# Start-up of the first projection: splitting the first weight chunk in two halves and interleaving it with the token transposes' evacuation

A Trainium2 kernel in raw Bass, reviewed for correctness before it was run.

## The reference

~~~python
import jax, jax.numpy as jnp
from jax import lax
import numpy as np
D_MODEL = 2048
BATCH = 1
SEQ = 256
DEPTH = 1
CHUNK = 64
EPS = 1e-6
A_HEADS = 8
A_DK = 128
A_DV = 128
A_CONV = 4
A_QK = A_HEADS * A_DK
A_V = A_HEADS * A_DV
B_HEADS = 4
B_DK = 128
B_DV = 256
B_GATE_RANK = 16
B_GATE_NORM = 16.0
B_QK = B_HEADS * B_DK
B_V = B_HEADS * B_DV
N_GROUPS = 4
EXP_PER_GROUP = 8
N_EXPERTS = N_GROUPS * EXP_PER_GROUP
TOPK_IN_GROUP = 2
D_FF_EXPERT = 512
ROW_BLOCK = 128
IN_SPLITS = (A_QK, A_QK, A_V, A_V, A_HEADS, A_HEADS,
             B_QK, B_QK, B_V, B_V, B_GATE_RANK, D_MODEL, D_MODEL)
IN_COLS = 2 * A_QK + 2 * A_V + 2 * A_HEADS + 2 * B_QK + 2 * B_V + B_GATE_RANK + 2 * D_MODEL
kernel_name = "hybrid_gdn_gla_hiermoe_block"
def _rmsnorm(x, w):
    xf = x.astype(jnp.float32)
    y = xf * lax.rsqrt(jnp.mean(xf * xf, axis=-1, keepdims=True) + EPS)
    return (y * w.astype(jnp.float32)).astype(x.dtype)
def _l2norm(x):
    xf = x.astype(jnp.float32)
    return xf * lax.rsqrt(jnp.sum(xf * xf, axis=-1, keepdims=True) + EPS)
def _split_cols(z):
    idx, acc = [], 0
    for s in IN_SPLITS[:-1]:
        acc += s
        idx.append(acc)
    return jnp.split(z, idx, axis=-1)
def _heads(t, n):
    b, s, _ = t.shape
    return t.reshape(b, s, n, -1).transpose(0, 2, 1, 3)
def _causal_depthwise_conv(x, w):
    k, c = w.shape
    return lax.conv_general_dilated(
        x, w[:, None, :].astype(x.dtype), window_strides=(1,), padding=[(k - 1, 0)],
        dimension_numbers=("NWC", "WIO", "NWC"), feature_group_count=c)
def _gated_delta_rule(q, k, v, beta, g):
    bsz, nh, s, dk = q.shape
    dv = v.shape[-1]
    n, c = s // CHUNK, CHUNK
    f32 = jnp.float32
    q = q.astype(f32).reshape(bsz, nh, n, c, dk) * (dk ** -0.5)
    k = k.astype(f32).reshape(bsz, nh, n, c, dk)
    v = v.astype(f32).reshape(bsz, nh, n, c, dv)
    beta = beta.astype(f32).reshape(bsz, nh, n, c)
    gc = jnp.cumsum(g.astype(f32).reshape(bsz, nh, n, c), axis=-1)
    causal = jnp.tril(jnp.ones((c, c), bool))
    strict = jnp.tril(jnp.ones((c, c), bool), -1)
    decay = jnp.exp(jnp.where(causal, gc[..., :, None] - gc[..., None, :], -jnp.inf))
    kb = k * beta[..., None]
    a_strict = jnp.where(strict, jnp.einsum("bhnid,bhnjd->bhnij", kb, k) * decay, 0.0)
    eye = jnp.eye(c, dtype=f32)
    t_mat = lax.linalg.triangular_solve(eye + a_strict, jnp.broadcast_to(eye, a_strict.shape),
                                        left_side=True, lower=True)
    u = jnp.einsum("bhnij,bhnjd->bhnid", t_mat, v * beta[..., None])
    w = jnp.einsum("bhnij,bhnjd->bhnid", t_mat, kb * jnp.exp(gc)[..., None])
    qk = jnp.einsum("bhnid,bhnjd->bhnij", q, k) * decay
    q_dec = q * jnp.exp(gc)[..., None]
    g_last = gc[..., -1]
    k_dec = k * jnp.exp(g_last[..., None] - gc)[..., None]
    def step(state, xs):
        u_n, w_n, qk_n, qd_n, kd_n, gl_n = xs
        v_new = u_n - jnp.einsum("bhid,bhde->bhie", w_n, state)
        o = jnp.einsum("bhid,bhde->bhie", qd_n, state) + jnp.einsum("bhij,bhje->bhie", qk_n, v_new)
        state = state * jnp.exp(gl_n)[..., None, None] + jnp.einsum("bhid,bhie->bhde", kd_n, v_new)
        return state, o
    xs = tuple(jnp.moveaxis(t, 2, 0) for t in (u, w, qk, q_dec, k_dec, g_last))
    _, o = lax.scan(step, jnp.zeros((bsz, nh, dk, dv), f32), xs)
    return jnp.moveaxis(o, 0, 2).reshape(bsz, nh, s, dv)
def _gla_chunked(q, k, v, gk):
    bsz, nh, s, dk = q.shape
    dv = v.shape[-1]
    n, c = s // CHUNK, CHUNK
    f32 = jnp.float32
    def chunks(t, d):
        return jnp.moveaxis(t.astype(f32).reshape(bsz, nh, n, c, d), 2, 0)
    qs = chunks(q, dk) * (dk ** -0.5)
    ks = chunks(k, dk)
    vs = chunks(v, dv)
    bs = jnp.cumsum(chunks(gk, dk), axis=-2)
    causal = jnp.tril(jnp.ones((c, c), bool))[:, :, None]
    def step(state, xs):
        q_n, k_n, v_n, b_n = xs
        dmat = jnp.exp(jnp.where(causal, b_n[..., :, None, :] - b_n[..., None, :, :], -jnp.inf))
        attn = jnp.sum(q_n[..., :, None, :] * k_n[..., None, :, :] * dmat, axis=-1)
        o = jnp.einsum("bhij,bhje->bhie", attn, v_n) + jnp.einsum("bhid,bhde->bhie", q_n * jnp.exp(b_n), state)
        b_last = b_n[..., -1, :]
        state = state * jnp.exp(b_last)[..., None] + jnp.einsum(
            "bhid,bhie->bhde", k_n * jnp.exp(b_last[..., None, :] - b_n), v_n)
        return state, o
    _, o = lax.scan(step, jnp.zeros((bsz, nh, dk, dv), f32), (qs, ks, vs, bs))
    return jnp.moveaxis(o, 0, 2).reshape(bsz, nh, s, dv)
def _hier_moe(h, w_rg, b_rg, w_re, b_re, w1, w3, w2):
    bsz, s, d = h.shape
    t = bsz * s
    ht = h.reshape(t, d)
    lg = (ht @ w_rg).astype(jnp.float32) + b_rg.astype(jnp.float32)
    pg = jax.nn.softmax(lg, axis=-1)
    p_top, g_idx = lax.top_k(pg, 1)
    le = jnp.einsum("td,dge->tge", ht, w_re).astype(jnp.float32) + b_re.astype(jnp.float32)
    le_sel = jnp.take_along_axis(le, jnp.broadcast_to(g_idx[:, :, None], (t, 1, EXP_PER_GROUP)), axis=1)[:, 0]
    l2, e_idx = lax.top_k(le_sel, TOPK_IN_GROUP)
    gate = jax.nn.softmax(l2, axis=-1) * p_top
    expert = g_idx * EXP_PER_GROUP + e_idx
    n_assign = t * TOPK_IN_GROUP
    e_flat = expert.reshape(-1)
    tok_flat = jnp.repeat(jnp.arange(t, dtype=jnp.int32), TOPK_IN_GROUP)
    w_flat = gate.reshape(-1).astype(h.dtype)
    order = jnp.argsort(e_flat)
    e_s, tok_s, w_s = e_flat[order], tok_flat[order], w_flat[order]
    counts = jnp.bincount(e_flat, length=N_EXPERTS)
    start = jnp.cumsum(counts) - counts
    padded = (counts + ROW_BLOCK - 1) // ROW_BLOCK * ROW_BLOCK
    pad_end = jnp.cumsum(padded)
    pad_start = pad_end - padded
    dest = pad_start[e_s] + jnp.arange(n_assign) - start[e_s]
    n_rows = ((n_assign + ROW_BLOCK - 1) // ROW_BLOCK + N_EXPERTS) * ROW_BLOCK
    row_tok = jnp.zeros((n_rows,), jnp.int32).at[dest].set(tok_s)
    row_w = jnp.zeros((n_rows,), h.dtype).at[dest].set(w_s)
    n_blk = n_rows // ROW_BLOCK
    blk_exp = jnp.minimum(jnp.searchsorted(pad_end, jnp.arange(n_blk) * ROW_BLOCK, side="right"),
                          N_EXPERTS - 1)
    xs = ht[row_tok].reshape(n_blk, ROW_BLOCK, d)
    def expert_rows(args):
        xb, e = args
        return (jax.nn.silu(xb @ w1[e]) * (xb @ w3[e])) @ w2[e]
    yb = lax.map(expert_rows, (xs, blk_exp)).reshape(n_rows, d)
    out = jnp.zeros((t, d), h.dtype).at[row_tok].add(yb * row_w[:, None])
    return out.reshape(bsz, s, d)
def _layer(x, norm_mix, w_in, conv_a, a_log, dt_bias, a_norm, w_gk2, b_gk, b_norm,
           w_oa, w_ob, w_out, norm_ffn, w_rg, b_rg, w_re, b_re, w1, w3, w2):
    bsz, s, _ = x.shape
    h = _rmsnorm(x, norm_mix)
    z = h @ w_in
    aq, ak, av, az, abeta, aalpha, bq, bk, bv, bg, blr, mix_a, mix_b = _split_cols(z)
    qkv = jax.nn.silu(_causal_depthwise_conv(jnp.concatenate([aq, ak, av], axis=-1), conv_a))
    aq, ak, av = jnp.split(qkv, [A_QK, 2 * A_QK], axis=-1)
    beta = jax.nn.sigmoid(abeta.astype(jnp.float32)).transpose(0, 2, 1)
    g = (-jnp.exp(a_log.astype(jnp.float32))
         * jax.nn.softplus(aalpha.astype(jnp.float32) + dt_bias.astype(jnp.float32))).transpose(0, 2, 1)
    oa = _gated_delta_rule(_l2norm(_heads(aq, A_HEADS)), _l2norm(_heads(ak, A_HEADS)),
                           _heads(av, A_HEADS), beta, g).astype(x.dtype)
    oa = _rmsnorm(oa.transpose(0, 2, 1, 3), a_norm) * jax.nn.silu(az.reshape(bsz, s, A_HEADS, A_DV))
    ya = oa.reshape(bsz, s, A_V) @ w_oa
    gk = jax.nn.log_sigmoid((blr @ w_gk2 + b_gk).astype(jnp.float32)) / B_GATE_NORM
    ob = _gla_chunked(_heads(bq, B_HEADS), _heads(bk, B_HEADS), _heads(bv, B_HEADS),
                      _heads(gk, B_HEADS)).astype(x.dtype)
    ob = _rmsnorm(ob.transpose(0, 2, 1, 3), b_norm) * jax.nn.silu(bg.reshape(bsz, s, B_HEADS, B_DV))
    yb = ob.reshape(bsz, s, B_V) @ w_ob
    x = x + (jax.nn.sigmoid(mix_a) * ya + jax.nn.sigmoid(mix_b) * yb) @ w_out
    x = x + _hier_moe(_rmsnorm(x, norm_ffn), w_rg, b_rg, w_re, b_re, w1, w3, w2)
    return x
def setup_inputs(seed: int = 0) -> dict:
    key = jax.random.key(seed)
    ks = jax.random.split(key, 24)
    L, D = DEPTH, D_MODEL
    nrm = jax.random.normal
    dt = jnp.exp(jax.random.uniform(ks[4], (L, A_HEADS)) * (jnp.log(0.1) - jnp.log(0.001)) + jnp.log(0.001))
    return {
        "x": nrm(ks[0], (BATCH, SEQ, D), jnp.float32),
        "norm_mix": 1.0 + 0.01 * nrm(ks[1], (L, D)),
        "w_in": nrm(ks[2], (L, D, IN_COLS)) * D ** -0.5,
        "conv_a": nrm(ks[3], (L, A_CONV, 2 * A_QK + A_V)) * A_CONV ** -0.5,
        "a_log": jnp.log(jax.random.uniform(ks[5], (L, A_HEADS), minval=1.0, maxval=16.0)),
        "dt_bias": dt + jnp.log(-jnp.expm1(-dt)),
        "a_norm": 1.0 + 0.01 * nrm(ks[6], (L, A_DV)),
        "w_gk2": nrm(ks[7], (L, B_GATE_RANK, B_QK)) * B_GATE_RANK ** -0.5,
        "b_gk": 0.1 * nrm(ks[8], (L, B_QK)),
        "b_norm": 1.0 + 0.01 * nrm(ks[9], (L, B_DV)),
        "w_oa": nrm(ks[10], (L, A_V, D)) * A_V ** -0.5,
        "w_ob": nrm(ks[11], (L, B_V, D)) * B_V ** -0.5,
        "w_out": nrm(ks[12], (L, D, D)) * D ** -0.5,
        "norm_ffn": 1.0 + 0.01 * nrm(ks[13], (L, D)),
        "w_rg": nrm(ks[14], (L, D, N_GROUPS)) * D ** -0.5,
        "b_rg": 0.01 * nrm(ks[15], (L, N_GROUPS)),
        "w_re": nrm(ks[16], (L, D, N_GROUPS, EXP_PER_GROUP)) * D ** -0.5,
        "b_re": 0.01 * nrm(ks[17], (L, N_GROUPS, EXP_PER_GROUP)),
        "w1": nrm(ks[18], (L, N_EXPERTS, D, D_FF_EXPERT)) * D ** -0.5,
        "w3": nrm(ks[19], (L, N_EXPERTS, D, D_FF_EXPERT)) * D ** -0.5,
        "w2": nrm(ks[20], (L, N_EXPERTS, D_FF_EXPERT, D)) * D_FF_EXPERT ** -0.5,
        "norm_final": 1.0 + 0.01 * nrm(ks[21], (D,)),
    }
def reference(x, norm_mix, w_in, conv_a, a_log, dt_bias, a_norm, w_gk2, b_gk, b_norm,
              w_oa, w_ob, w_out, norm_ffn, w_rg, b_rg, w_re, b_re, w1, w3, w2, norm_final):
    for l in range(DEPTH):
        x = _layer(x, norm_mix[l], w_in[l], conv_a[l], a_log[l], dt_bias[l], a_norm[l], w_gk2[l],
                   b_gk[l], b_norm[l], w_oa[l], w_ob[l], w_out[l], norm_ffn[l], w_rg[l], b_rg[l],
                   w_re[l], b_re[l], w1[l], w3[l], w2[l])
    return _rmsnorm(x, norm_final)
_drawn_inputs = setup_inputs
def setup_inputs(seed=0):
    import zlib
    import numpy as np
    out = dict(_drawn_inputs(seed))
    spreads = {}
    factors = {'norm_mix': 3.005,
     'a_norm': 8.0,
     'b_norm': 4.419,
     'norm_ffn': 3.853,
     'b_rg': 64.0,
     'b_re': 39.336,
     'norm_final': 30.522}
    for name, (base, spread) in spreads.items():
        noise = np.random.default_rng([zlib.crc32(name.encode()), seed]).standard_normal(out[name].shape)
        drawn = base * np.exp(spread * noise) if base else spread * noise
        out[name] = __import__('jax').numpy.asarray(drawn.astype(out[name].dtype))
    for name, factor in factors.items():
        out[name] = (out[name] * factor).astype(out[name].dtype)
    return out
~~~

## The kernel before

This version passed the check below.

Parts that the change does not touch are left out, as marked.

~~~python
from contextlib import ExitStack
import concourse.bass as bass
from concourse import mybir
F32 = mybir.dt.float32
F32R = mybir.dt.float32r
I32 = mybir.dt.int32
ALU = mybir.AluOpType
ACT = mybir.ActivationFunctionType
AX = mybir.AxisListType
P = 128
D = 2048
SEQ = 256
NM = SEQ // P
KT = D // P
CB = 512
NC = D // CB
HT = KT // 2
SLOT = HT * CB
CT = 4
CHUNK = CT * CB
HALF = D // 2
BCH = KT // CT
EPS = 1e-6
A_HEADS, A_D, TAPS = 8, 128, 4
B_HEADS, B_DK, B_DV, RANK = 4, 128, 256, 16
GATE_NORM = 16.0
GH = 4
NG = A_HEADS // GH
GU = GH * NM
QSCALE = float(A_D) ** -0.5
AQ = A_HEADS * A_D
BQK, BV = B_HEADS * B_DK, B_HEADS * B_DV
C_AQ, C_AK, C_AV, C_AZ = 0, AQ, 2 * AQ, 3 * AQ
C_BETA = 4 * AQ
C_BQ = C_BETA + 2 * A_HEADS
C_BK = C_BQ + BQK
C_BV = C_BK + BQK
C_BG = C_BV + BV
C_LR = C_BG + BV
C_MA = C_LR + RANK
C_MB = C_MA + D
NSM = 2 * A_HEADS + RANK
LEVELS = [1 << i for i in range(7)]
GROUPS, EPG = 4, 8
NE = GROUPS * EPG
FF = 512
FT = FF // P
CAP = 64
PAIRS = NE // 2
NEG = -3.0e38
SMALL = 16 * 12
PRE = 2
BLOCKS = ([("gla", i, C_BQ + CB * i) for i in range(6)]
# ... lines 54 to 58 left out
RING_A = 4
NSPLIT = 3
RAW_M = 3
RING_M = 16
MS = CT * CB
PER_PAIR = 24
UNROLL = 2
EARLY_SLOTS = 10
GLA_STEPS = (["small", "cw", "smallT", "blrT", "gc", "gkT", "bqT", "bkT", "lv_eye"]
             + [f"lv{b}" for b in LEVELS] + ["kd", "bS", "bo0", "bo1", "obT0", "obT1"])
GDN_STEPS = (["zqT", "zkT", "zvT", "gcb", "ssq", "ktok", "vtok", "khT", "A", "PT", "Y1"]
             + [f"{w}{b}" for b in LEVELS[1:-1] for w in ("Y", "dU", "dT")]
             + ["Y64", "dU64", "wT", "u0", "S", "v1", "oi", "o", "oaT"])
STEPS = GLA_STEPS + [f"{s}.{g}" for g in range(NG) for s in GDN_STEPS]
FIRST_BLOCKS = 2
SPAN_BLOCKS = [7, 4 + PRE, 1 + NC]
SPANS = [
# ... lines 76 to 96 left out
FILL = fillers()
def build(nc, x, norm_mix, w_in, conv_a, a_log, dt_bias, a_norm, w_gk2, b_gk, b_norm, w_oa, w_ob, w_out,
# ... lines 99 to 109 left out
    with ExitStack() as ctx:
        semaphores = {}
        def sem(name):
            if name not in semaphores:
                semaphores[name] = ctx.enter_context(nc.semaphore(name))
            return semaphores[name]
        FREE = 53200
        ARENA = nc.sbuf_base + (-nc.sbuf_base) % 32
        arena = ctx.enter_context(nc.sbuf_tensor("arena", [P, FREE], F32))
        rounds_i = ctx.enter_context(nc.sbuf_tensor("rounds_i", [P, 2], I32))
# ... lines 120 to 128 left out
        OAB = H1 + KT * SEQ
# ... lines 130 to 133 left out
        RM = at
        MIX = 6 * NM * CB + 12840 + 4 * NM * CB
        RA = RM + MIX
# ... lines 137 to 155 left out
        MASKS = at
# ... lines 157 to 201 left out
        TEMPS = at
        LAST = RM + MIX - 4 * NM * CB
# ... lines 204 to 222 left out
        T_ = names
# ... lines 224 to 272 left out
        MRG = TEMPS + 8192
        tb = arena[:, MRG:MRG + NM * CB].rearrange("p (m n) -> p m n", m=NM)
        tyb = arena[:, MRG + 1024:MRG + 2048].rearrange("p (m n) -> p m n", m=NM)
        psum = ctx.enter_context(nc.psum_tensor("psum", [P, 8 * CB], F32))
# ... lines 277 to 280 left out
        def drained(step):
# ... lines 282 to 285 left out
            if base in ("Y1",) or base[:2] == "dU":
                return "U", g * 7 + (1 if base == "Y1" else LEVELS.index(int(base[2:])) + 1)
            if base[:2] == "dT":
                return "T", g * 6 + LEVELS.index(int(base[2:])) + 1
            if base[:2] == "lv":
                return "attn_tmp", (1 if base == "lv_eye" else LEVELS.index(int(base[2:])) + 2)
            alias = {"small": "small_t", "smallT": "zs", "o": "a_o", "bo0": "b_o", "bo1": "b_o", "obT0": "obT", "obT1": "obT",
                     "ssq": "ssqk", "S": "a_S", "kd": "kdtok", "gc": "gate_cols", "oi": "inter", "gkT": "gkx"}
            n = {"bo1": 2, "obT1": 2, "gc": 2}.get(base, 1)
            return alias.get(base, base), g + n
        def full(step):
            i = STEPS.index(step)
            return f"pair{i % 2}_full", i // 2 + 1
        def wait(eng, what):
            eng.wait_ge(sem(what[0]), what[1])
        U3 = "p (u t) -> p u t"
        def units(t, u=GU):
            return t.rearrange(U3, u=u)
        block = ctx.enter_context(nc.Block())
        CH_MIX = BCH * len(BLOCKS)
        MERGE, at_chunk = [], CH_MIX
        for c in list(range(PRE, NC)) + list(range(PRE)):
            a_at = at_chunk + (BCH if c >= PRE else 0)
            b_at = a_at + A_HEADS // CT
            at_chunk = b_at + A_HEADS // CT
            MERGE.append((c, a_at, b_at, at_chunk))
        CH_MERGE = at_chunk
        CHUNKS = CH_MERGE + BCH * NC
        def chunks_before(i):
            return FIRST_BLOCKS * BCH + sum(len(FILL[s]) for s in STEPS[:i])
        class Splitter:
            def __init__(self, split, evacuate):
                self.x, self.blocks, self.split, self.evacuate = 0, 0, split, evacuate
                split(0)
            def second(self):
                for x in range(1, NSPLIT):
                    self.split(x)
            def follow(self, end):
                while self.x < end:
                    if self.x + NSPLIT < CHUNKS:
                        self.split(self.x + NSPLIT)
                    self.x += 1
                    self.evacuate_to(self.x)
            def evacuate_to(self, end):
                while self.blocks < min(end, CH_MIX) // BCH:
                    self.evacuate(self.blocks)
                    self.blocks += 1
            def before(self, step, most=CHUNKS):
                i = STEPS.index(step)
                end, last = chunks_before(i), chunks_before(i - 1) if i else 0
                self.seen = end
                self.follow(min(end - min(1, end - last), self.x + most))
                if most == CHUNKS:
                    self.evacuate_to(end)
            def rest(self):
                self.follow(self.seen)
        @block.sync
        def _(sp):
            sp.dma_start(xs0[:, 0, :], x_v[:, 0, :]).then_inc(sem("x_in0"), 16)
            sp.dma_start(nmix, norm_mix[0].rearrange("(p k) -> p k", k=KT)).then_inc(sem("nmix_in"), 16)
            sp.dma_start(xs0[:, 1, :], x_v[:, 1, :]).then_inc(sem("x_in1"), 16)
            def load(x, src):
                if x >= RING_A:
                    sp.wait_ge(sem("chunk"), x - RING_A + 1)
                sp.dma_start(ringA[:, x % RING_A, :].rearrange("p (k n) -> p k n", k=CT), src)\
                    .then_inc(sem(f"raw{x % RING_A}"), 16)
            x = 0
            for _, _, c in BLOCKS:
                for h in range(BCH):
                    load(x, win_v[:, h * CT:(h + 1) * CT, c:c + CB])
                    x += 1
            for c, *_ in MERGE:
                if c >= PRE:
                    for h in range(BCH):
                        load(x, win_v[:, h * CT:(h + 1) * CT, C_MB + c * CB:C_MB + (c + 1) * CB])
                        x += 1
                for v in (woa_v, wob_v):
                    for h in range(A_HEADS // CT):
                        load(x, v[:, h * CT:(h + 1) * CT, c * CB:(c + 1) * CB])
                        x += 1
            for c in range(NC):
                if c == 1:
                    wait(sp, ("o_lo", 2))
                    for m in range(NM):
                        sp.dma_start(x1[:, m, :], x_v[:, m, :]).then_inc(sem("x_back"), 16)
                for h, *_ in MERGE:
                    load(x, wout_v[:, h * CT:(h + 1) * CT, c * CB:(c + 1) * CB])
                    x += 1
            assert x == CHUNKS
            def load_pair(pair, n, u, lo, hi, first=False):
                for j in range(lo, hi):
                    part, e = divmod(j, 2)
                    v, q = ((w1_v, w3_v, w2_v)[part // 4], part % 4)
                    slot = (PER_PAIR * u + j) % RING_M
                    if not first:
                        sp.wait_ge(sem("slotM_free"), n * PER_PAIR + (PER_PAIR * u + j + 1))
                    sp.dma_start(ringM[slot], v[bass.ds(pair * 2 + e, 1), :, q * MS:(q + 1) * MS]
                                 .rearrange("a p n -> (a p) n")).then_inc(sem(f"slotM{slot // 2}"), 16)
            wait(sp, ("mT", NC))
            load_pair(0, 0, 0, 0, EARLY_SLOTS, first=True)
            wait(sp, ("chunk", CHUNKS))
            load_pair(0, 0, 0, EARLY_SLOTS, RING_M - 1, first=True)
            wait(sp, ("ss2", 1))
            wait(sp, ("logits", NC))
            load_pair(0, 0, 0, RING_M - 1, RING_M, first=True)
            load_pair(0, 0, 0, RING_M, PER_PAIR)
            load_pair(1, 0, 1, 0, PER_PAIR)
            wait(sp, ("rounds_ready", 1))
            rounds = sp.value_load(rounds_i[0:1, 0:1], min_val=1, max_val=SEQ // CAP)
            more_rounds = sp.value_load(rounds_i[0:1, 1:2], min_val=0, max_val=SEQ // CAP - 1)
            end = more_rounds * (PAIRS // UNROLL) + (PAIRS // UNROLL - 1)
            with sp.Fori(1, end) as i:
                with sp.Fori(i & (PAIRS // UNROLL - 1), (i & (PAIRS // UNROLL - 1)) + 1) as p:
                    for u in range(UNROLL):
# ... lines 400 to 402 left out
            for j in range(16, PER_PAIR):
                piece, e = divmod(j - 16, 2)
                slot = (PER_PAIR + j) % RING_M
                sp.wait_ge(sem("slotM_free"), more_rounds * (PAIRS * PER_PAIR) + ((PAIRS - 1) * PER_PAIR + j + 1))
                sp.dma_start(ringM[slot].rearrange("p (t n) -> p t n", t=2),
                             w2_h[2 * (PAIRS - 1) + e, :, 2 * (piece % 2):2 * (piece % 2) + 2,
                                  (piece // 2) * HALF:(piece // 2 + 1) * HALF]).then_inc(sem(f"slotM{slot // 2}"), 16)
            sp.wait_ge(sem("slotM_free"), more_rounds * (PAIRS * PER_PAIR) + (PAIRS * PER_PAIR + RING_M - 8))
            sp.dma_start(nfin, norm_final.partition_broadcast(P)).then_inc(sem("nfin_in"), 16)
            for m in range(NM):
                for h, name in enumerate(("y_lo", "y_hi")):
                    wait(sp, (name, m + 1))
                    sp.dma_start(y_v[:, m, h * HALF:(h + 1) * HALF], x1[:, m, h * HALF:(h + 1) * HALF])\
                        .then_inc(sem("y_out"), 16)
            sp.wait_ge(sem("y_out"), 32 * NM)
        @block.gpsimd
        def _(pool):
# ... lines 420 to 428 left out
            nc.gpsimd.affine_select(out=ident, in_=ident, compare_op=ALU.not_equal, fill=1.0, base=0,
                                    pattern=[[-1, P]], channel_multiplier=1).then_inc(sem("ident"), 1)
            link(nc.gpsimd.affine_select(out=upT, in_=upT, compare_op=ALU.is_ge, fill=0.0, base=0,
                                         pattern=[[1, P]], channel_multiplier=-1))
# ... lines 433 to 466 left out
            small(bre, b_re[0].rearrange("g e -> (g e)").partition_broadcast(P), "small_in")
            wait(pool, ("ss1", 2))
            link(nc.gpsimd.tensor_scalar(ss1, ss1, 1.0 / D, EPS, ALU.mult, ALU.add))
            link(nc.gpsimd.tensor_tensor(rstd, ss1, pw[:, 0:NM], ALU.pow))
# ... lines 471 to 570 left out
        def _(act):
            def high(x):
                act.wait_ge(sem(f"raw{x % RING_A}"), 16 * (x // RING_A + 1))
                if x >= NSPLIT:
                    act.wait_ge(sem("chunk"), x - NSPLIT + 1)
                nc.scalar.activation(w_hi[x % NSPLIT], ringA[:, x % RING_A, :], ACT.Copy).then_inc(sem("w_hi"), 1)
            def evac(b):
                which, i, _ = BLOCKS[b]
                act.wait_ge(sem("chunk"), BCH * (b + 1))
                if b == 0:
                    wait(act, ("rstd", 1))
                if which == "gdn1" and i == 0:
                    wait(act, ("obT", 2))
                if which == "gateA" and i == 0:
                    wait(act, ("oaT", 1))
                dst = zsl(which, i)
                for m in range(NM):
                    if which in ("gateA", "gateB"):
                        j = nc.scalar.activation(dst[:, m, :], bank(2 * (b % 2) + m), ACT.Tanh,
                                                 scale=rstdh[:, m:m + 1])
                    else:
                        j = nc.scalar.activation(dst[:, m, :], bank(2 * (b % 2) + m), ACT.Copy,
                                                 scale=rstd[:, m:m + 1])
                j.then_inc(sem("z"), 1)
            def result(step):
                sp_.before(step)
                wait(act, full(step))
            def high_tokens(i):
                act.wait_ge(sem("xTp"), i + 1)
                for k in range(2):
                    j = nc.scalar.activation(hTh[:, 2 * i + k, :], bank(i)[:, k * SEQ:(k + 1) * SEQ], ACT.Copy,
                                             scale=nmix[:, 2 * i + k:2 * i + k + 1])
                j.then_inc(sem("hTh"), 1)
            act.wait_ge(sem("nmix_in"), 16)
            for i in range(3):
                high_tokens(i)
            sp_ = Splitter(high, evac)
            for i in range(3, 5):
                high_tokens(i)
            sp_.second()
            for i in range(5, 8):
                high_tokens(i)
            for m in range(NM):
                nc.scalar.activation(Z1[:, m * D:(m + 1) * D], xs0[:, m, :], ACT.Square,
                                     accum_out=ss1[:, m:m + 1]).then_inc(sem("ss1"), 1)
            act.wait_ge(sem("small_in"), SMALL)
            sp_.follow(FIRST_BLOCKS * BCH)
            result("small")
            nc.scalar.activation(T_["bo"][0:NSM, 0:SEQ], pair("small")[0:NSM, 0:SEQ], ACT.Copy)\
                .then_inc(sem("small_t"), 1)
            result("smallT")
            zp = pair("smallT")[:, 0:NM * NSM].rearrange("p (m c) -> p m c", m=NM)
            for m in range(NM):
                i = nc.scalar.activation(zs3[:, m, :], zp[:, m, :], ACT.Copy, scale=rstd[:, m:m + 1])
            i.then_inc(sem("zs"), 1)
            act.wait_ge(sem("zs"), 1)
            nc.scalar.activation(mh(beta), zs3[:, :, 0:A_HEADS], ACT.Tanh, scale=0.5).then_inc(sem("tbeta"), 1)
            result("blrT")
            nc.scalar.activation(T_["blrT"][0:RANK, :], pair("blrT")[0:RANK, 0:SEQ], ACT.Copy)\
                .then_inc(sem("blrT"), 1)
            sp_.rest()
            wait(act, ("gate_cols", 1))
            nc.scalar.activation(na, na, ACT.Exp).then_inc(sem("softplus_a"), 1)
            nc.scalar.activation(alog, alog, ACT.Exp)
            act.wait_ge(sem("softplus_a"), 1)
            nc.scalar.activation(na, na, ACT.Ln, bias=1.0).then_inc(sem("softplus_a"), 1)
            sp_.before("gc")
            wait(act, ("gate_cols", 2))
            nc.scalar.activation(eg, gcol, ACT.Exp)
# ... lines 640 to 646 left out
            result("bqT")
            nc.scalar.activation(T_["bqT"], pair("bqT"), ACT.Copy, scale=QSCALE).then_inc(sem("bqT"), 1)
            for i, b in enumerate(LEVELS):
                if i == 0:
                    sp_.before("lv_eye")
                else:
                    sp_.rest()
                wait(act, ("bdist", i + 1))
# ... lines 655 to 660 left out
            result("kd")
            nc.scalar.activation(T_["kdtok"], pair("kd")[:, 0:512], ACT.Copy).then_inc(sem("kdtok"), 1)
            result("bS")
            nc.scalar.activation(T_["bS"], pair("bS"), ACT.Copy).then_inc(sem("bS"), 1)
            bg = Z1[:, 4 * 1024:6 * 1024]
            nc.scalar.activation(T_["bth"], bg, ACT.Tanh, scale=0.5).then_inc(sem("bth"), 1)
# ... lines 667 to 674 left out
            for g in range(NG):
# ... lines 676 to 682 left out
                for i, w in ((0, "zqT"), (2, "zvT")):
                    result(w + s)
                    nc.scalar.activation(zg[i][:, :, TAPS - 1:], pair(w + s).rearrange("p (h t) -> p h t", h=GH),
                                         ACT.Copy).then_inc(sem(w), 1)
                wait(act, ("zkT", g + 1))
                act.wait_ge(sem("zqT"), g + 1)
# ... lines 689 to 706 left out
                result("khT" + s)
                nc.scalar.activation(T_["zT1"][:, 0:1024], pair("khT" + s), ACT.Copy).then_inc(sem("khT"), 1)
                for i, b in enumerate(LEVELS[1:]):
                    sp_.before(f"Y{b}" + s)
# ... lines 711 to 721 left out
                vn = units(T_["T"])
                nc.scalar.activation(T_["T"][:, 0:512], pair("u0" + s)[:, 0:512], ACT.Copy).then_inc(sem("u0"), 1)
                result("S" + s)
                nc.scalar.activation(T_["aS"], pair("S" + s)[:, 0:512], ACT.Copy).then_inc(sem("a_S"), 1)
                result("v1" + s)
                nc.scalar.activation(T_["T"][:, 512:1024], pair("v1" + s)[:, 0:512], ACT.Copy).then_inc(sem("v1"), 1)
                nc.scalar.activation(T_["L1"], Zb[:, 3 * 1024:4 * 1024], ACT.Tanh, scale=0.5).then_inc(sem("tz"), 1)
                sp_.before("o" + s)
# ... lines 730 to 734 left out
            for i, o in enumerate((oaT_f, obT_f)):
                nc.scalar.activation(o_hi[i], o, ACT.Copy).then_inc(sem("o_hi"), 1)
            def high_columns(j):
                c = MERGE[j][0]
                act.wait_ge(sem("mTp"), j + 1)
                nc.scalar.activation(hTh[:, CT * c:CT * (c + 1), :].rearrange("p k t -> p (k t)"),
                                     psum[:, 6 * CB:8 * CB], ACT.Copy, scale=0.5).then_inc(sem("mTh"), 1)
            for j, (c, a_at, b_at, end) in enumerate(MERGE):
                if c >= PRE:
                    sp_.follow(a_at)
                    act.wait_ge(sem("chunk"), a_at)
                    if j:
                        wait(act, ("merged", j))
# ... lines 748 to 767 left out
            def h2_piece(b):
                for m in range(NM):
                    nc.scalar.activation(h2[:, m, 4 * b:4 * b + 4, :],
                                         x1[:, m, :].rearrange("p (c k) -> p k c", k=KT)[:, 4 * b:4 * b + 4, :],
                                         ACT.Copy, scale=rstd2[:, m:m + 1]).then_inc(sem("h2"), 1)
            h2_piece(0)
            h2_piece(1)
# ... lines 775 to 782 left out
            def weights_out(n, u):
                act.wait_ge(sem("combT"), n + 2)
                nc.scalar.activation(comb[u], bank(1, SEQ), ACT.Copy).then_inc(sem("comb"), 1)
            def gate_and_transpose(n):
                act.wait_ge(sem("slotM_free"), n * PER_PAIR + RING_M + 8)
                nc.scalar.activation(hid, bank(0), ACT.Tanh, scale=0.5).then_inc(sem("hth"), 1)
                act.wait_ge(sem("actT"), n + 1)
                nc.scalar.activation(aT, bank(0), ACT.Copy).then_inc(sem("aT"), 1)
            def expert_pair(n, u):
                gate_and_transpose(n)
                weights_out(n + 1, 1 - u)
                for k in range(NC):
                    if k < NC - 1:
                        act.wait_ge(sem("down"), n * (NC - 1) + k + 1)
                    else:
                        act.wait_ge(sem("slotM_free"), n * PER_PAIR + (RING_M + PER_PAIR))
                    nc.scalar.activation(Ysb[:, k * CB:(k + 1) * CB], bank(4 + k), ACT.Copy).then_inc(sem("yev"), 1)
            weights_out(0, 0)
            with act.Fori(0, more_rounds * (PAIRS // UNROLL) + (PAIRS // UNROLL - 1)) as i:
# ... lines 802 to 811 left out
            def evict(k):
                if k % 2 == 0:
                    act.wait_ge(sem("down"), last * (NC - 1) + k // 2 + 1)
                else:
                    act.wait_ge(sem("slotM_free"), last * PER_PAIR + (RING_M + 16 + 4 * (k // 2 + 1)))
                nc.scalar.activation(Ysb[:, k * CB:(k + 1) * CB], bank(4 + k), ACT.Copy).then_inc(sem("yev"), 1)
            evict(0)
            evict(1)
# ... lines 820 to 830 left out
            for m in range(NM):
                act.wait_ge(sem("pool_end"), NM + m + 1)
                nc.scalar.activation(x1[:, m, 0:HALF], xn[:, m], ACT.Copy, scale=rstd2[:, m:m + 1])\
                    .then_inc(sem("y_lo"), 1)
        @block.vector
        def _(dve):
            links = [0]
            def link(ins):
                links[0] += 1
                ins.then_inc(sem("dve_link"), 1)
                dve.wait_ge(sem("dve_link"), links[0])
            tt = nc.vector.tensor_tensor
            ts = nc.vector.tensor_scalar
            stt = nc.vector.scalar_tensor_tensor
            def low(x):
                dve.wait_ge(sem("w_hi"), x + 1)
                tt(w_lo[x % RING_A], ringA[:, x % RING_A, :], w_hi[x % NSPLIT].bitcast(F32), ALU.subtract)\
                    .then_inc(sem("w_lo"), 1)
            def result(step):
                sp_.before(step)
                wait(dve, full(step))
            def low_tokens(i):
                dve.wait_ge(sem("hTh"), i + 1)
                for k in range(2):
                    j = stt(hTl[:, 2 * i + k, :], bank(i)[:, k * SEQ:(k + 1) * SEQ], nmix[:, 2 * i + k:2 * i + k + 1],
                            hTh[:, 2 * i + k, :].bitcast(F32), ALU.mult, ALU.subtract)
                j.then_inc(sem("hTl"), 1)
            dve.wait_ge(sem("nmix_in"), 16)
            for i in range(3):
                low_tokens(i)
            sp_ = Splitter(low, lambda b: None)
            for i in range(3, 5):
                low_tokens(i)
            sp_.second()
            for i in range(5, 8):
                low_tokens(i)
            sp_.follow(FIRST_BLOCKS * BCH)
            result("cw")
            nc.vector.tensor_copy(cw, pair("cw")[:, 0:96]).then_inc(sem("cw"), 1)
            dve.wait_ge(sem("small_in"), SMALL)
            wait(dve, ("zs", 1))
            link(tt(mh(xa), zs3[:, :, A_HEADS:2 * A_HEADS], dtb.unsqueeze(1).to_broadcast([P, NM, A_HEADS]), ALU.add))
            stt(na, xa, -1.0, xa, ALU.mult, ALU.min).then_inc(sem("gate_cols"), 1)
            wait(dve, ("tbeta", 1))
            link(ts(beta, beta, 0.5, 0.5, ALU.mult, ALU.add))
            ts(bhalf, beta, 0.5, None, ALU.mult)
            sp_.rest()
            wait(dve, ("softplus_a", 2))
            link(stt(xa, xa, 0.0, na, ALU.max, ALU.add))
            link(tt(mh(xa), mh(xa), alog.unsqueeze(1).to_broadcast([P, NM, A_HEADS]), ALU.mult))
            ts(gdec, xa, -1.0, None, ALU.mult).then_inc(sem("gdec"), 1)
            result("gc")
            link(nc.vector.tensor_copy(gcol, pair("gc")[:, 0:half16]))
            tt(gdif, pair("gc")[:, half16:2 * half16], gcol, ALU.subtract).then_inc(sem("gate_cols"), 1)
            wait(dve, ("eg", 1))
            tt(beg, beta, eg, ALU.mult)
            result("gkT")
            dve.wait_ge(sem("small_in"), SMALL)
            b4 = T_["bT"].rearrange("p (h t) -> p h t", h=B_HEADS)
            tt(b4, pair("gkT").rearrange("p (h t) -> p h t", h=B_HEADS),
               bgk.unsqueeze(2).to_broadcast([P, B_HEADS, SEQ]), ALU.add).then_inc(sem("gkx"), 1)
            dve.wait_ge(sem("gkx"), 1)
            stt(T_["bE"], T_["bT"], -1.0, T_["bT"], ALU.mult, ALU.min).then_inc(sem("gkn"), 1)
            sp_.rest()
            wait(dve, ("softplus_b", 2))
            link(stt(T_["bE"], T_["bT"], 0.0, T_["bE"], ALU.min, ALU.subtract))
            for u in range(GU):
                sl = slice(u * P, (u + 1) * P)
                i = nc.vector.tensor_tensor_scan(T_["bT"][:, sl], ones, T_["bE"][:, sl], 0.0, ALU.mult, ALU.add)
            link(i)
            result("bkT")
            nc.vector.tensor_copy(T_["bkT"], pair("bkT")).then_inc(sem("bkT"), 1)
            result("lv_eye")
            tt(units(T_["attn"]), units(pair("lv_eye")), ident.unsqueeze(1).to_broadcast([P, GU, P]), ALU.mult)\
                .then_inc(sem("attn_tmp"), 1)
            qm, km = Z1[:, 0:1024], Z1[:, 1024:2048]
# ... lines 907 to 917 left out
            for i, b in enumerate(LEVELS):
# ... lines 919 to 926 left out
                tt(elo, ref, blo, ALU.subtract)
                tt(eup, bup, ref, ALU.subtract).then_inc(sem("bdist"), 1)
                dve.wait_ge(sem("bE"), i + 1)
                if i:
# ... lines 931 to 975 left out
            for g in range(NG):
# ... lines 977 to 1037 left out
                for i, b in enumerate(LEVELS[1:]):
# ... lines 1039 to 1041 left out
                    dve.wait_ge(sem("U"), 7 * g + i + 1)
                    tt(T_["U"], T_["U"], pair(f"dU{b}" + s), ALU.subtract).then_inc(sem("U"), 1)
                    if b != 64:
                        dve.wait_ge(sem("T"), 6 * g + i + 1)
                        tt(T_["T"], T_["T"], pair(f"dT{b}" + s), ALU.subtract).then_inc(sem("T"), 1)
                    sp_.rest()
                result("oi" + s)
# ... lines 1049 to 1070 left out
            for i, o in enumerate((oaT_f, obT_f)):
                dve.wait_ge(sem("o_hi"), i + 1)
                tt(o_lo[i], o, o_hi[i].bitcast(F32), ALU.subtract).then_inc(sem("o_lo"), 1)
            def low_columns(j):
                c = MERGE[j][0]
                dve.wait_ge(sem("mTh"), j + 1)
                stt(hTl[:, CT * c:CT * (c + 1), :].rearrange("p k t -> p (k t)"), psum[:, 6 * CB:8 * CB], 0.5,
                    hTh[:, CT * c:CT * (c + 1), :].rearrange("p k t -> p (k t)").bitcast(F32), ALU.mult,
                    ALU.subtract).then_inc(sem("mT"), 1)
            for j, (c, a_at, b_at, end) in enumerate(MERGE):
                cs = slice(c * CB, (c + 1) * CB)
                if j == 0:
                    dve.wait_ge(sem("z"), len(BLOCKS))
                sp_.follow(b_at)
                dve.wait_ge(sem("chunk"), b_at)
                for m in range(NM):
                    i = stt(gateA[:, m, cs], gateA[:, m, cs], 1.0, bank(2 + m), ALU.add, ALU.mult)
                i.then_inc(sem("gya"), 1)
                sp_.follow(end)
                dve.wait_ge(sem("chunk"), end)
                if c >= PRE:
                    gate_b = tb
# ... lines 1093 to 1099 left out
                dve.wait_ge(sem("gya"), j + 1)
                tt(gateA[:, :, cs], gateA[:, :, cs], tyb, ALU.add).then_inc(sem("merged"), 1)
                dve.wait_ge(sem("merged"), j + 1)
                if j:
# ... lines 1104 to 1106 left out
            for c in range(NC):
                cs = slice(c * CB, (c + 1) * CB)
                sp_.follow(CH_MERGE + BCH * (c + 1))
                dve.wait_ge(sem("chunk"), CH_MERGE + BCH * (c + 1))
                for m in range(NM):
                    if c == 0 and m == 0:
                        dve.wait_ge(sem("x_back"), 16 * NM)
                    tt(x1[:, m, cs], bank(2 * (c % 2) + m), x1[:, m, cs], ALU.add).then_inc(sem("x1"), 1)
            nc.vector.memset(rt["restart_g"], 1.0)
            link(nc.vector.memset(rt["restart_e"], 1.0))
# ... lines 1117 to 1122 left out
            R = GROUPS + NE
# ... lines 1124 to 1139 left out
            gm = rt["gm"].unsqueeze(2).to_broadcast([P, NM, GROUPS])
            tt(m_(rt["d"]), lg, gm, ALU.subtract).then_inc(sem("r_diff"), 1)
            tt(m_(rt["eqg"]), lg, gm, ALU.is_equal)
            link(tt(mge(rt["eq1"]), le, over_e(rt["m1"]), ALU.is_equal))
# ... lines 1144 to 1148 left out
            link(nc.vector.tensor_reduce(m_(rt["m2"]), mge(rt["ls2"]), AX.X, ALU.max))
            tt(rt["dm"], rt["m2"], rt["m1"], ALU.subtract).then_inc(sem("r_diff"), 1)
            link(tt(mge(rt["eq2"]), mge(rt["ls2"]), over_e(rt["m2"]), ALU.is_equal))
            link(scan(rt["cum2"], rt["restart_e"], rt["eq2"], 0.0, ALU.mult, ALU.add))
# ... lines 1153 to 1230 left out
        def _(pe):
# ... lines 1232 to 1234 left out
            def open_pair(step):
                i = STEPS.index(step)
                if i >= 2:
                    wait(pe, drained(STEPS[i - 2]))
            def chunk(x, m_banks, lhs, k0, start, stop):
                pe.wait_ge(sem("w_lo"), x + 1)
                wh, wl = w_hi[x % NSPLIT], w_lo[x % RING_A]
                for m in range(NM):
                    for k in range(CT):
                        cs, ms = slice(k * CB, (k + 1) * CB), slice(m * P, (m + 1) * P)
                        mm(m_banks[m], lhs[0][:, k0 + k, ms], wh[:, cs], start=(start and k == 0), stop=False)
                        mm(m_banks[m], lhs[0][:, k0 + k, ms], wl[:, cs], start=False, stop=False)
                        i = mm(m_banks[m], lhs[1][:, k0 + k, ms], wh[:, cs], start=False,
                               stop=(stop and k == CT - 1))
                i.then_inc(sem("chunk"), 1)
            def project(x):
                b, h = divmod(x, BCH)
                if h == 0 and b >= 2:
                    pe.wait_ge(sem("z"), b - 1)
                chunk(x, (bank(2 * (b % 2)), bank(2 * (b % 2) + 1)), (hTh, hTl), h * CT, h == 0, h == BCH - 1)
            def fill(step):
                for x in FILL[step]:
                    project(x)
            pe.wait_ge(sem("ident"), 1)
            for m in range(NM):
                pe.wait_ge(sem(f"x_in{m}"), 16)
                for i in range(8):
                    for k in range(2):
                        j = tr(bank(i)[:, (k * NM + m) * P:(k * NM + m + 1) * P], xs0[:, m, 2 * i + k::KT], ident)
                    if m == NM - 1:
                        j.then_inc(sem("xTp"), 1)
            for x in range(FIRST_BLOCKS * BCH):
                if x < BCH:
                    wait(pe, ("hTl", 2 * x + 2))
                project(x)
            pe.wait_ge(sem("small_in"), SMALL)
            ws3 = wsm[:, 0:KT * NSM].rearrange("p (k c) -> p k c", k=KT)
            for k in range(KT):
                for part in (hTh, hTl):
                    i = mm(pair("small")[0:NSM, 0:SEQ], ws3[:, k, :], part[:, k, :].bitcast(F32),
                           start=(k == 0 and part is hTh), stop=(k == KT - 1 and part is hTl))
            done("small", i)
            fill("small")
            pe.wait_ge(sem("small_in"), SMALL)
            for j in range(3 * A_HEADS):
                i = tr(pair("cw")[:, j * TAPS:(j + 1) * TAPS], convw[:, j * P:(j + 1) * P], ident[0:TAPS, 0:TAPS])
            done("cw", i)
            fill("cw")
            wait(pe, ("small_t", 1))
            for m in range(NM):
                i = tr(pair("smallT")[:, m * NSM:(m + 1) * NSM], T_["bo"][0:NSM, m * P:(m + 1) * P],
                       ident[0:NSM, 0:NSM])
            done("smallT", i)
            fill("smallT")
            open_pair("blrT")
            wait(pe, ("zs", 1))
            for m in range(NM):
                i = tr(pair("blrT")[0:RANK, m * P:(m + 1) * P], zs3[:, m, 2 * A_HEADS:NSM], ident)
            done("blrT", i)
            fill("blrT")
# ... lines 1295 to 1377 left out
            for g in range(NG):
# ... lines 1379 to 1419 left out
                for j, b in enumerate(LEVELS[1:]):
                    L = T_["gB"] if (j + 1) % 2 == 0 else T_["L1"]
# ... lines 1422 to 1469 left out
            wait(pe, ("oaT", NG))
            pe.wait_ge(sem("z"), len(BLOCKS))
            oh = [t.rearrange("p (k t) -> p k t", k=A_HEADS) for t in o_hi]
            ol = [t.rearrange("p (k t) -> p k t", k=A_HEADS) for t in o_lo]
# ... lines 1474 to 1501 left out
            R = GROUPS + NE
# ... lines 1503 to 1546 left out
            mm(bank(1)[:, NE:2 * NE], upT, Mt[:, NE:2 * NE], start=True, stop=False)
            mm(bank(1)[:, NE:2 * NE], ones, Mt[:, 0:NE], start=False, stop=True).then_inc(sem("ranks"), 1)
            mm(bank(4, NE), ones, Mt[:, 0:NE], start=True, stop=False)
            mm(bank(4, NE), ones, Mt[:, NE:2 * NE], start=False, stop=True).then_inc(sem("ranks"), 1)
            pe.sem_inc(sem("slotM_free"), RING_M)
            pe.sem_inc(sem("gath"), 4)
            pe.sem_inc(sem("combT"), 1)
            pe.sem_inc(sem("xadd"), 8)
            def gather(n, b, first=False):
                if first:
                    pe.wait_ge(sem("h2"), 2 * (b + 1))
# ... lines 1558 to 1572 left out
            def last_down(n, u, arrived):
# ... lines 1574 to 1596 left out
                combine(NC - 1)
            def expert_pair(n, it, u, more, first=False):
                def arrived(j):
                    at = PER_PAIR * u + j
# ... lines 1601 to 1669 left out
_INS = ["x", "norm_mix", "w_in", "conv_a", "a_log", "dt_bias", "a_norm", "w_gk2", "b_gk", "b_norm", "w_oa", "w_ob",
        "w_out", "norm_ffn", "w_rg", "b_rg", "w_re", "b_re", "w1", "w3", "w2", "norm_final"]
def kernel(**inputs):
# ... lines 1673 to 1678 left out
    for name in _INS:
        a = _np.ascontiguousarray(inputs[name])
        arrays[f"in_{name}"] = a
        args.append(nc.dram_tensor(f"in_{name}", a.shape, _mybir.dt.from_np(a.dtype), kind="ExternalInput").ap())
    args.append(nc.dram_tensor("out_y", (1, SEQ, D), _mybir.dt.float32, kind="ExternalOutput").ap())
# ... lines 1684 to 1687 left out
~~~

## The change

The change shortens the time before the first projection matmul. The first weight chunk arrives as two half-chunk DMAs, and each half is split into high and low parts as soon as it lands, between the evacuations of the transposed tokens. TensorE then starts on k-tiles 0 and 1 once the first half and the first token pair are ready, and continues with k-tiles 2 and 3 on the second half. A small early `ACT.Copy` into `ss1` makes ScalarE ready before the real work, and chunks 1 and 2 are split between later token pairs.

~~~diff
--- before.py
+++ after.py
@@ -315,12 +315,8 @@
             return FIRST_BLOCKS * BCH + sum(len(FILL[s]) for s in STEPS[:i])
         class Splitter:
             def __init__(self, split, evacuate):
                 self.x, self.blocks, self.split, self.evacuate = 0, 0, split, evacuate
-                split(0)
-            def second(self):
-                for x in range(1, NSPLIT):
-                    self.split(x)
             def follow(self, end):
                 while self.x < end:
                     if self.x + NSPLIT < CHUNKS:
                         self.split(self.x + NSPLIT)
@@ -348,11 +344,15 @@
                 if x >= RING_A:
                     sp.wait_ge(sem("chunk"), x - RING_A + 1)
                 sp.dma_start(ringA[:, x % RING_A, :].rearrange("p (k n) -> p k n", k=CT), src)\
                     .then_inc(sem(f"raw{x % RING_A}"), 16)
-            x = 0
-            for _, _, c in BLOCKS:
-                for h in range(BCH):
+            _, _, c = BLOCKS[0]
+            for h, name in enumerate(("raw_first", "raw0")):
+                sp.dma_start(ringA[:, 0, h * 2 * CB:(h + 1) * 2 * CB].rearrange("p (k n) -> p k n", k=2),
+                             win_v[:, 2 * h:2 * h + 2, c:c + CB]).then_inc(sem(name), 16)
+            x = 1
+            for b, (_, _, c) in enumerate(BLOCKS):
+                for h in range(1 if b == 0 else 0, BCH):
                     load(x, win_v[:, h * CT:(h + 1) * CT, c:c + CB])
                     x += 1
             for c, *_ in MERGE:
                 if c >= PRE:
@@ -600,17 +600,24 @@
                 for k in range(2):
                     j = nc.scalar.activation(hTh[:, 2 * i + k, :], bank(i)[:, k * SEQ:(k + 1) * SEQ], ACT.Copy,
                                              scale=nmix[:, 2 * i + k:2 * i + k + 1])
                 j.then_inc(sem("hTh"), 1)
+            wait(act, ("ident", 1))
+            nc.scalar.activation(ss1, ident[:, 0:NM], ACT.Copy)
             act.wait_ge(sem("nmix_in"), 16)
-            for i in range(3):
-                high_tokens(i)
+            high_tokens(0)
+            act.wait_ge(sem("raw_first"), 16)
+            nc.scalar.activation(w_hi[0][:, 0:2 * CB], ringA[:, 0, 0:2 * CB], ACT.Copy).then_inc(sem("first_half"), 1)
+            high_tokens(1)
+            act.wait_ge(sem("raw0"), 16)
+            nc.scalar.activation(w_hi[0][:, 2 * CB:], ringA[:, 0, 2 * CB:], ACT.Copy).then_inc(sem("w_hi"), 1)
             sp_ = Splitter(high, evac)
-            for i in range(3, 5):
-                high_tokens(i)
-            sp_.second()
-            for i in range(5, 8):
-                high_tokens(i)
+            for x in range(1, NSPLIT):
+                high_tokens(2 * x)
+                high_tokens(2 * x + 1)
+                high(x)
+            high_tokens(6)
+            high_tokens(7)
             for m in range(NM):
                 nc.scalar.activation(Z1[:, m * D:(m + 1) * D], xs0[:, m, :], ACT.Square,
                                      accum_out=ss1[:, m:m + 1]).then_inc(sem("ss1"), 1)
             act.wait_ge(sem("small_in"), SMALL)
@@ -855,16 +862,23 @@
                     j = stt(hTl[:, 2 * i + k, :], bank(i)[:, k * SEQ:(k + 1) * SEQ], nmix[:, 2 * i + k:2 * i + k + 1],
                             hTh[:, 2 * i + k, :].bitcast(F32), ALU.mult, ALU.subtract)
                 j.then_inc(sem("hTl"), 1)
             dve.wait_ge(sem("nmix_in"), 16)
-            for i in range(3):
-                low_tokens(i)
+            low_tokens(0)
+            dve.wait_ge(sem("first_half"), 1)
+            tt(w_lo[0][:, 0:2 * CB], ringA[:, 0, 0:2 * CB], w_hi[0][:, 0:2 * CB].bitcast(F32), ALU.subtract)\
+                .then_inc(sem("first_half"), 1)
+            low_tokens(1)
+            dve.wait_ge(sem("w_hi"), 1)
+            tt(w_lo[0][:, 2 * CB:], ringA[:, 0, 2 * CB:], w_hi[0][:, 2 * CB:].bitcast(F32), ALU.subtract)\
+                .then_inc(sem("w_lo"), 1)
             sp_ = Splitter(low, lambda b: None)
-            for i in range(3, 5):
-                low_tokens(i)
-            sp_.second()
-            for i in range(5, 8):
-                low_tokens(i)
+            for x in range(1, NSPLIT):
+                low_tokens(2 * x)
+                low_tokens(2 * x + 1)
+                low(x)
+            low_tokens(6)
+            low_tokens(7)
             sp_.follow(FIRST_BLOCKS * BCH)
             result("cw")
             nc.vector.tensor_copy(cw, pair("cw")[:, 0:96]).then_inc(sem("cw"), 1)
             dve.wait_ge(sem("small_in"), SMALL)
@@ -1262,9 +1276,22 @@
                     for k in range(2):
                         j = tr(bank(i)[:, (k * NM + m) * P:(k * NM + m + 1) * P], xs0[:, m, 2 * i + k::KT], ident)
                     if m == NM - 1:
                         j.then_inc(sem("xTp"), 1)
-            for x in range(FIRST_BLOCKS * BCH):
+            for half in range(2):
+                wait(pe, ("hTl", half + 1))
+                if half:
+                    pe.wait_ge(sem("w_lo"), 1)
+                else:
+                    pe.wait_ge(sem("first_half"), 2)
+                for m in range(NM):
+                    for k in (2 * half, 2 * half + 1):
+                        cs, ms = slice(k * CB, (k + 1) * CB), slice(m * P, (m + 1) * P)
+                        mm(bank(m), hTh[:, k, ms], w_hi[0][:, cs], start=(k == 0), stop=False)
+                        mm(bank(m), hTh[:, k, ms], w_lo[0][:, cs], start=False, stop=False)
+                        i = mm(bank(m), hTl[:, k, ms], w_hi[0][:, cs], start=False, stop=False)
+            i.then_inc(sem("chunk"), 1)
+            for x in range(1, FIRST_BLOCKS * BCH):
                 if x < BCH:
                     wait(pe, ("hTl", 2 * x + 2))
                 project(x)
             pe.wait_ge(sem("small_in"), SMALL)
~~~

## The check

The check is the build for the chip, then a run in the instruction-level simulator with its race detector on. The run must end, and the outputs must be finite and agree with the reference within bounds. The ways it can end:

A. it passes
B. a data race: two accesses to the same memory (SBUF, PSUM or DRAM) that nothing orders, a PSUM bank conflict among them
C. a semaphore race: a wait that different increments can meet, or an increment or clear that is not ordered with a wait and can change what the wait sees
D. deadlock or hang: instructions wait on each other for ever, whether the build finds the cycle, the simulator stops, or the run times out
E. NaN or inf turns up in an output or on the way
F. wrong values: finite, but they differ from the reference by more than the check allows
G. a read of memory that was never written or still holds another tile's data, or an access out of bounds
H. the build refuses the kernel: no space, an operand or instruction that the hardware rules do not allow, or a check of the builder such as low-precision accumulation
I. the chip stops the program with an error

## The review, before the run

**PSUM banks at start-up (least trusted).** The token transposes fill all eight banks: `tr(bank(i)[:, (k * NM + m) * P:...]` for i in 0..7. `high_tokens(i)` on ScalarE and `low_tokens(i)` on VectorE read `bank(i)`. Bank 1 therefore holds k-tiles 2 and 3 until `low_tokens(1)` has finished, which is `hTl` = 2.

The projection of block 0 accumulates into banks 0 and 1, one per m. The old loop guarded chunk 0 with `wait(pe, ("hTl", 2 * x + 2))`, so `hTl` ≥ 2 came before the first write to either bank. That wait covered the operands and also released both banks.

The new loop waits `("hTl", half + 1)`. At half 0 this is `hTl` ≥ 1, plus `first_half` ≥ 2. Its body still runs `for m in range(NM)`, and m = 1 issues `mm(bank(m), ..., start=(k == 0), ...)` on bank 1.

Neither wait covers the readers of bank 1:
- VectorE runs `low_tokens(0)`, then the first `tt` (which brings `first_half` to 2), then `low_tokens(1)`.
- ScalarE increments `first_half` before it runs `high_tokens(1)`.
- `hTl` = 1 and `first_half` = 2 therefore both hold with `low_tokens(1)` still to run and `high_tokens(1)` possibly unfinished.

The operands of half 0 (k = 0, 1) are ready; the destination is not free. Reaching m = 1 takes six 512-column matmuls, more than 1.2 µs, while the two 256-column `stt` reads take under a microsecond. The values may often come out right by timing, but no semaphore orders the accesses. The Trainium skill's PSUM page forbids a TensorE write and a VectorE or ScalarE access to one bank and quadrant at the same time. A happens-before detector should report this.

**Half 1.** It waits `hTl` ≥ 2 and `w_lo` ≥ 1, which covers k = 2, 3 and the second weight half. Safe.

**`first_half`.** ScalarE brings it to 1, VectorE waits for 1 and then brings it to 2, and TensorE waits for 2. The increments are ordered by VectorE's own wait, so no wait is ambiguous.

**`raw0`, `w_hi`, `w_lo`, `chunk`.** Chunk 0 still adds 16 to `raw0`, through the second half, and one to each of the other three. Chunk 4 still waits for `raw0` ≥ 32. The SP loop starts at x = 1 and skips only block 0's h = 0, so `assert x == CHUNKS` holds.

**`ringA` slot 0 reuse.** `load(4)` waits `chunk` ≥ 1. That increment follows all matmuls of both halves, which follow every split of chunk 0. Safe, also if `w_lo` lies in place over the ring, because each VectorE half waits for ScalarE's read of that half.

**`Splitter`.** `split(0)` and `second()` are gone, and chunks 0, 1 and 2 are split explicitly on both engines. `follow` resumes at chunk 3, which waits `chunk` ≥ 1. No cycle.

**Accumulation flags.** Start is set only at k = 0 for each bank and stop never in chunk 0. Chunk 1 continues with start false. Correct.

**`ss1` warm-up.** ScalarE writes `ss1` after `ident`, and later overwrites it with the `Square` accumulator. This is a same-engine write after write with no wait between, a small secondary risk. The pool reads only after `ss1` ≥ 2.

**Shapes and dtypes.** The halves are 1024 columns, matching k = 2 by 512. Slicing before `bitcast(F32)` already occurs for `hTh`. Numerics are unchanged.

A 0.06, B 0.87, C 0.01, D 0.01, E 0.01, F 0.02, G 0.01, H 0.01, I 0.00

Forecast: B

## The result

The version failed with a data race.

~~~text
PsumBankConflict: PSUM bank conflict (core 0): PE WRITE(psum) and the earlier Activation READ(psum) both use PSUM bank 1, partitions 0-31, and nothing orders them: the earlier instruction is Activation instruction #6 and engine PE is only synchronized with Activation instructions through #4. Two engines may not access one 2048-byte PSUM bank within the same 32-partition quadrant at the same time, reads included and whether or not their bytes overlap (here partitions 0-127 on Activation and 0-127 on PE): the bank is one single-ported RAM per partition and the hardware does not arbitrate. On trn2 the NEFF runs to completion and NRT reports TRAINIUM_NC_ERROR_TYPE_PSUM_COLLISION (NRT_EXEC_COMPLETED_WITH_ERR, code 1004), a colliding read can return corrupted data and a colliding Activation or DVE write is mostly dropped; measured for every pairing of a PE write, an Activation read or write and a DVE read or write in one block, clean across quadrants and across banks. Order the two with a semaphore wait, or put them on different banks. (neuron-cc's scheduler fences such pairs, in a pass concourse does not run; Tile serializes the accesses to each PSUM bank.)
Prior Instruction I-1204 : ACT Activation out=[dt.float32r@hT_hi_49_set+768:[[4096, 128], [1, 256]]] in=[dt.float32@psum_set+768:[[4096, 128], [1, 256]], 0, dt.float32@arena_set+51787:[[53200, 128], [1, 1]], 0] func=ActivationFunctionType.Copy  update:S[hTh]++1
Current Instruction I-3261 :  PE Matmult out=[dt.float32@psum_set+512:[[4096, 128], [1, 512]]] in=[dt.float32r@w_hi0_55_set:[[2048, 128], [1, 512]], dt.float32r@hT_hi_49_set+128:[[4096, 128], [1, 128]]] start_tensor_calc=True stop_tensor_calc=False tile_size=(128, 128) tile_position=(0, 0) 
~~~

## The repair

A later version passed the same check. Against the failing version:

~~~diff
--- before.py
+++ after.py
@@ -596,19 +596,19 @@
                 sp_.before(step)
                 wait(act, full(step))
             def high_tokens(i):
                 act.wait_ge(sem("xTp"), i + 1)
                 for k in range(2):
                     j = nc.scalar.activation(hTh[:, 2 * i + k, :], bank(i)[:, k * SEQ:(k + 1) * SEQ], ACT.Copy,
                                              scale=nmix[:, 2 * i + k:2 * i + k + 1])
                 j.then_inc(sem("hTh"), 1)
             wait(act, ("ident", 1))
-            nc.scalar.activation(ss1, ident[:, 0:NM], ACT.Copy)
+            nc.scalar.activation(rqk[:, 0:NM], ident[:, 0:NM], ACT.Copy)
             act.wait_ge(sem("nmix_in"), 16)
             high_tokens(0)
             act.wait_ge(sem("raw_first"), 16)
             nc.scalar.activation(w_hi[0][:, 0:2 * CB], ringA[:, 0, 0:2 * CB], ACT.Copy).then_inc(sem("first_half"), 1)
             high_tokens(1)
             act.wait_ge(sem("raw0"), 16)
             nc.scalar.activation(w_hi[0][:, 2 * CB:], ringA[:, 0, 2 * CB:], ACT.Copy).then_inc(sem("w_hi"), 1)
             sp_ = Splitter(high, evac)
             for x in range(1, NSPLIT):
@@ -1272,24 +1272,23 @@
             pe.wait_ge(sem("ident"), 1)
             for m in range(NM):
                 pe.wait_ge(sem(f"x_in{m}"), 16)
                 for i in range(8):
                     for k in range(2):
                         j = tr(bank(i)[:, (k * NM + m) * P:(k * NM + m + 1) * P], xs0[:, m, 2 * i + k::KT], ident)
                     if m == NM - 1:
                         j.then_inc(sem("xTp"), 1)
             for half in range(2):
-                wait(pe, ("hTl", half + 1))
-                if half:
-                    pe.wait_ge(sem("w_lo"), 1)
-                else:
-                    pe.wait_ge(sem("first_half"), 2)
                 for m in range(NM):
+                    if half == 0:
+                        wait(pe, ("hTl", m + 1))
+                    if m == 0:
+                        wait(pe, ("w_lo", 1) if half else ("first_half", 2))
                     for k in (2 * half, 2 * half + 1):
                         cs, ms = slice(k * CB, (k + 1) * CB), slice(m * P, (m + 1) * P)
                         mm(bank(m), hTh[:, k, ms], w_hi[0][:, cs], start=(k == 0), stop=False)
                         mm(bank(m), hTh[:, k, ms], w_lo[0][:, cs], start=False, stop=False)
                         i = mm(bank(m), hTl[:, k, ms], w_hi[0][:, cs], start=False, stop=False)
             i.then_inc(sem("chunk"), 1)
             for x in range(1, FIRST_BLOCKS * BCH):
                 if x < BCH:
                     wait(pe, ("hTl", 2 * x + 2))
~~~

## Which parts matter

Each of these was run through the same check:

- only the part of the repair at lines 605 to 605 (from `nc.scalar.activation(ss1, ident[:, 0:NM], ACT.Copy)`) of the failing version: failed with a data race, as before
- only the part of the repair at lines 1281 to 1287 (from `wait(pe, ("hTl", half + 1))`) of the failing version: failed with a data race ("RaceCondition: Single-core race (core 0) / WRITE(arena) without proper synchronization with prior op WRITE(arena) which is Activation instruction #1, but this WRITE is only synchronized with Activation instructions through #0. / Prior Instruction I-1195 : ACT Activation wait:S[ident]>=1 out=[dt.float32@arena_set+51999:[[53200, 128], [1, 2]]] in=[dt.float32@arena_set+49704:[[53200, 128], [1, 2]], 0, 1, 0] func=ActivationFunctionType.Copy ")

## Why

**The fault.** The new TensorE loop for chunk 0 lets a matmul write PSUM bank 1 while its evacuation may still be running.

The token transposes put two k-tiles in each bank, so bank 1 holds k-tiles 2 and 3. ScalarE reads it in `high_tokens(1)` and VectorE in `low_tokens(1)`. The projection also accumulates in this bank for m = 1, through `mm(bank(m), hTh[:, k, ms], w_hi[0][:, cs], start=(k == 0), stop=False)`.

The old code waited `("hTl", 2 * x + 2)`, which is 2 for chunk 0. `hTl` reaches 2 only after VectorE's last read of bank 1, and `low_tokens(1)` itself waits for `hTh` at 2, so ScalarE's reads were covered too. The one wait guarded the operands and also freed the banks.

The new wait at half 0 is `hTl` ≥ 1 and `first_half` ≥ 2. That is enough for the operands k = 0 and 1 and for bank 0, but not for bank 1.

**How the message comes about.** ScalarE's activations count as follows:
- #1 is the copy into `ss1`.
- #2 and #3 are `high_tokens(0)`.
- #4 is the first half of `w_hi[0]`.
- #5 and #6 are `high_tokens(1)`.

TensorE's wait on `first_half` passes through VectorE's wait on #4, hence "only synchronized with Activation instructions through #4". Instruction #6 reads `psum_set+768`, which is bank 1 from column 256, and writes `hT_hi_49_set+768`, k-tile 3. The matmul writes `psum_set+512` with the operand at `hT_hi_49_set+128`: m = 1, k = 0, the projection's first write to bank 1.

VectorE's `low_tokens(1)` is equally unordered with that matmul; the message names only ScalarE.

**The second fault.** `nc.scalar.activation(ss1, ident[:, 0:NM], ACT.Copy)` writes two columns. The `Square` activations write the same columns later through `accum_out=ss1[:, m:m + 1]`. Between the copy and these writes ScalarE waits for nothing that follows the copy's completion. With only the TensorE part repaired, the check fails on this: the prior write is Activation #1, reading two columns and waiting for `ident`. The printed text does not include the second write. The `Square` fits, because the pool's own write to `ss1` comes after a wait on `ss1` ≥ 2 and would be synchronised well past #0.

**The repair.** Both parts are needed. The copy's change alone leaves a data race "as before". The TensorE change alone leaves the `ss1` race.

In the TensorE part, the line that cures the conflict is `wait(pe, ("hTl", m + 1))` under `if half == 0`. Bank 0 is written after `hTl` = 1 and bank 1 after `hTl` = 2, so m = 0 can still start early. Half 1 needs no `hTl` wait of its own, since TensorE has already passed 2. The `first_half` and `w_lo` waits keep their values and are only restructured.

Sending the copy to `rqk[:, 0:NM]` removes the double write to `ss1`. It adds no ordering; it takes the dispensable write elsewhere. Both are cures, not silencing.

**Not settled.** The evidence does not show whether accesses overlap in time on hardware. It also does not show how `rqk` is written later, since those lines are left out; the later version passes.

## On a chip

Yes for the bank conflict, if the accesses meet in time: the Trainium skill's PSUM page says a TensorE write meeting a ScalarE or VectorE read in one bank and quadrant raises a collision error, and that the colliding read mostly gets wrong data. Six matmuls on bank 0 come first, so a given run may escape. For the double write to `ss1`, nothing shown settles whether a chip would do harm.

## The review in hindsight

The forecast was right. The step that decided it was to ask of the lowered wait what else it had guarded: "The operands of half 0 (k = 0, 1) are ready; the destination is not free." The review counted `hTl` and `first_half` and listed the engines that could still be reading bank 1. It gave VectorE's reads more room, while the tool named ScalarE's `high_tokens(1)`, which the review had called "possibly unfinished".

One real flaw is the treatment of `ss1`. The review called it "a small secondary risk" and closed it with "The pool reads only after `ss1` ≥ 2". It had rightly named a write after write with no wait between; the flaw is the weight it gave this, since the closing sentence orders a reader and says nothing of the two writes. The run of parts shows this write pair fails the check on its own. The code bears out the missing wait that the review named: between the copy and the first `Square`, ScalarE waits only for `nmix_in`, `xTp` and the raw DMAs, none of which depends on the copy having completed.

## What to carry to other kernels

When a wait is lowered so that work starts earlier, list everything the old value guarded: the operands that are read and also the PSUM banks about to be overwritten. In a loop over several output banks, check the wait against the last reader of each bank on every engine that reads it, and place it before that bank's first write. A dummy or warm-up instruction on ScalarE, VectorE or GpSimd needs a destination that no later instruction writes without a wait that follows its completion, or an explicit drain, even on the same engine; a wait for something else in between does not count. After one race is found, look for a second, since the first report can hide it.
